# A change to a kernel

A Trainium2 kernel in raw Bass. Each change is traced through the code before it is run; then its result is given, and at the end why.

## The inputs

From the reference program:

~~~python
D_MODEL = 1024
BATCH = 1
SEQ = 1024
DEPTH = 1
CHUNK = 64
HEAD_DIM = 64
A_HEADS = 8
A_KV_HEADS = 2
A_GROUP = A_HEADS // A_KV_HEADS
WINDOW = 128
WINDOW_CHUNKS = WINDOW // CHUNK
BAND = WINDOW_CHUNKS * CHUNK
B_HEADS = 4
B_V_DIM = 2 * HEAD_DIM
Q_BLOCK = 128
A_Q = A_HEADS * HEAD_DIM
A_KV = A_KV_HEADS * HEAD_DIM
B_QK = B_HEADS * 2 * HEAD_DIM
B_V = B_HEADS * B_V_DIM
D_MIX = A_Q + B_V
D_IN = A_Q + 2 * A_KV + 2 * B_QK + B_V
SPLITS = [A_Q, A_Q + A_KV, A_Q + 2 * A_KV, A_Q + 2 * A_KV + B_QK, A_Q + 2 * A_KV + 2 * B_QK]
N_BUCKETS = 32
MAX_DISTANCE = 128
D_FF = 2816
CONV_WIDTH = 3
D_PLE = 256
NEG_INF = -1e30
EPS = 1e-6
kernel_name = 'hybrid_swa_sink_diffattn_convffn_block'
_drawn_inputs = setup_inputs
def setup_inputs(seed: int = 0) -> dict:
    key = jax.random.key(seed)
    ks = jax.random.split(key, 20)
    f32 = jnp.float32
    nrm = lambda k, shp, sc: jax.random.normal(k, shp, f32) * sc
    return {
        'x': nrm(ks[0], (BATCH, SEQ, D_MODEL), 1.0),
        'p': nrm(ks[1], (DEPTH, BATCH, SEQ, D_PLE), 1.0),
        'w_in': nrm(ks[2], (DEPTH, D_MODEL, D_IN), D_MODEL ** -0.5),
        'w_out': nrm(ks[3], (DEPTH, D_MIX, D_MODEL), D_MIX ** -0.5),
        'sinks': nrm(ks[4], (DEPTH, A_HEADS), 0.5),
        'lambda_q': nrm(ks[5], (DEPTH, 2, HEAD_DIM), 0.1),
        'lambda_k': nrm(ks[6], (DEPTH, 2, HEAD_DIM), 0.1),
        'subln_gain': 1.0 + nrm(ks[7], (DEPTH, B_V_DIM), 0.02),
        'rel_bias': nrm(ks[8], (N_BUCKETS, A_HEADS + B_HEADS), 0.5),
        'norm_mix': 1.0 + nrm(ks[9], (DEPTH, D_MODEL), 0.02),
        'norm_ffn': 1.0 + nrm(ks[10], (DEPTH, D_MODEL), 0.02),
        'norm_ple': 1.0 + nrm(ks[11], (DEPTH, D_MODEL), 0.02),
        'w_ffn_in': nrm(ks[12], (DEPTH, D_MODEL, 2 * D_FF), D_MODEL ** -0.5),
        'conv_w': nrm(ks[13], (DEPTH, CONV_WIDTH, D_FF), CONV_WIDTH ** -0.5),
        'conv_b': nrm(ks[14], (DEPTH, D_FF), 0.01),
        'w_ffn_out': nrm(ks[15], (DEPTH, D_FF, D_MODEL), D_FF ** -0.5),
        'w_ple': nrm(ks[16], (DEPTH, D_PLE, D_MODEL), D_PLE ** -0.5),
        'w_ple_gate': nrm(ks[17], (DEPTH, D_MODEL, D_MODEL), D_MODEL ** -0.5),
        'norm_final': 1.0 + nrm(ks[18], (D_MODEL,), 0.02),
    }
def setup_inputs(seed=0):
    import zlib
    import numpy as np
    out = dict(_drawn_inputs(seed))
    spreads = {}
    factors = {'sinks': 64.0,
     'subln_gain': 5.159,
     'norm_mix': 2.819,
     'norm_ffn': 4.352,
     'norm_ple': 64.0,
     'conv_b': 25.338,
     'norm_final': 8.444}
    for name, (base, spread) in spreads.items():
        noise = np.random.default_rng([zlib.crc32(name.encode()), seed]).standard_normal(out[name].shape)
        drawn = base * np.exp(spread * noise) if base else spread * noise
        out[name] = __import__('jax').numpy.asarray(drawn.astype(out[name].dtype))
    for name, factor in factors.items():
        out[name] = (out[name] * factor).astype(out[name].dtype)
    return out
~~~

## The kernel

This version passes the check below. Parts that the changes do not touch are left out, as marked.

~~~python
import math
from contextlib import ExitStack
import numpy as np
import concourse.bass as bass
from concourse import mybir
F32 = mybir.dt.float32
F32R = mybir.dt.float32r
ALU = mybir.AluOpType
ACT = mybir.ActivationFunctionType
AX = mybir.AxisListType
P = 128
D = 1024
SEQ = 1024
KD = D // P
NT = SEQ // P
CHUNK = 64
NCH = SEQ // CHUNK
HD = 64
# ... lines 19 to 26 left out
Q_SCALE = HD ** -0.5
QA0, KA0, VA0 = 0, 512, 640
QB0, KB0, VB0 = 768, 1280, 1792
HALF = 512
# ... lines 31 to 48 left out
def build(nc, x, p, w_in, w_out, sinks, lambda_q, lambda_k, subln_gain, rel_bias, norm_mix, norm_ffn,
          norm_ple, w_ffn_in, conv_w, conv_b, w_ffn_out, w_ple, w_ple_gate, norm_final, onehot,
          out, bias_rows, mix_a, mix_b):
    ctx = ExitStack()
    early = ExitStack()
    attn = ExitStack()
    late = ExitStack()
    def sb(stack, name, shape, dt=F32):
        return stack.enter_context(nc.sbuf_tensor(name, shape, dt))
# ... lines 58 to 61 left out
    first = ExitStack()
    act_t = sb(first, "act_t", [P, 2, KD, SEQ], F32R)
    first.close()
    act_f = sb(ctx, "act_f", [P, 2 * KD * SEQ])
# ... lines 66 to 68 left out
    ps = ctx.enter_context(nc.psum_tensor("ps", [P, 8, HALF], F32))
    psf = ps[:, :, :].rearrange("p b n -> p (b n)")
    k_a = sb(attn, "k_a", [P, 2, SEQ], F32R)
    v_a = sb(attn, "v_a", [P, 2 * NT, 2, P], F32R)
    w_raw = sb(attn, "w_raw", [P, KD, P])
    wq = sb(attn, "wq", [P, 12 * D], F32R)
    w_sl = wq[:, 0:4 * D].rearrange("p (s l k n) -> p s l k n", s=2, l=2, k=KD)
    qk = wq[:, 4 * D:12 * D].rearrange("p (s u l n) -> p s u l n", s=2, u=2, l=2)
# ... lines 77 to 79 left out
    lamt = sb(attn, "lamt", [P, 8])
    farc = sb(attn, "farc", [P, BH])
    x_in = sb(early, "x_in", [P, 2, D])
    xs0 = sb(early, "xs0", [P, 2, D])
    g_mix = sb(early, "g_mix", [P, D])
    wv_raw = sb(early, "wv_raw", [P, 2, KD, P])
    prow = sb(early, "prow", [P, P])
    oneh = sb(early, "oneh", [NB, NREL])
    relb = sb(early, "relb", [NB, AH + BH])
    brow = sb(early, "brow", [AH + BH, NREL])
# ... lines 90 to 95 stand in the diff
    bias_a = sb(attn, "bias_a", [P, 2, 2, P])
    g_sub = sb(attn, "g_sub", [P, P])
    o_sb = sb(attn, "o_sb", [P, 2, P])
# ... lines 99 to 105 stand in the diff
    V_CUT = 3 * P
    raws = [wv_raw[:, 0], wv_raw[:, 1], w_raw[:, :, :],
            xs0[:, 1, :].rearrange("p (k n) -> p k n", k=KD), wv_raw[:, 0]]
    q_a = wq[:, 4 * D:12 * D].rearrange("p (s l c u q) -> p s l c u q", s=2, l=2, c=NCH, u=2)
    raw = sb(late, "raw", [P, 3, D])
    h = sb(late, "h", [P, NT, D])
    wbuf = sb(late, "wbuf", [P, 16 * D], F32R)
    xs = sb(late, "xs", [P, 2, D])
    g_ffn = sb(late, "g_ffn", [P, D])
    a_buf = sb(late, "a_buf", [P, D + 8])
    conv = sb(late, "conv", [P, D])
    gel = sb(late, "gel", [P, D])
    more = sb(late, "more", [P, 2 * D + HALF], F32R)
    late.close()
    other = ExitStack()
    raw_f = sb(other, "raw_f", [P, 3 * D])
# ... lines 122 to 125 left out
    other.close()
    def bits(ap):
        return ap.bitcast(F32)
    def wo(k, part):
        if k < 2:
            return act_t[:, part, 2 + k, :]
        at = {4: (0, 1), 5: (2, 3), 6: (4, 5), 2: (11, 12), 3: (13, 14), 7: (10, 15)}[k][part] * D
        return wbuf[:, at:at + D]
    HALF_X = slice(0, HALF), slice(HALF, SEQ)
# ... lines 135 to 143 left out
    def w_half(f, gate, half):
        return w_tile(f, gate)[:, HALF_X[half]]
# ... lines 146 to 173 left out
    x_blk = [[act_f[:, l * KD * SEQ + k * SEQ + HALF * hf:l * KD * SEQ + k * SEQ + HALF * (hf + 1)]
# ... lines 175 to 188 left out
    def wg_raw(r):
        return act_f[:, (KD + r) * SEQ:(KD + r + 1) * SEQ]
# ... lines 191 to 208 left out
    names = """a_stored ident_ready cols_in cols_t onehot_in brow_t brow_ready brow_out bias_in consts_in
    consts_ready consts_scaled gain_in sq0 ms0 pow0 xs0_ready tr0 xhi0 xlo0 wv_hi wv_lo vproj vhi vlo vshift
    w_loaded w_hi w_lo unit_done unit_hi unit_lo
    a_scores a_logits a_exp a_probs a_turned a_thi a_tlo a_pv a_ohi a_olo
# ... lines 213 to 219 left out
    S = type("S", (), sems)
# ... lines 221 to 223 left out
    raw_loaded = ring("raw_loaded", 3)
    b_stored = ring("b_stored", 2)
    x_again = ring("x_again", NT)
    tiles = [[(KA0, P)]]
    for s in range(2):
        for u in range(2):
            tiles.append([(QA0 + HD * (2 * s + u), HD), (QA0 + HD * (4 + 2 * s + u), HD)])
    for hh in range(BH):
        tiles.append([(QB0 + P * hh, P)])
# ... lines 233 to 242 stand in the diff
        return NA + 2 + n if n < HALVES - NA - 2 else None
    def turned_with(n):
        if n % NT == 0:
            return ()
        ms = (n - 5, n - 4) if n % NT == 1 else (n - 4,)
        return tuple(m for m in ms if 0 <= m < NBS)
    def y_bank(n, m):
        at = 5 * HALF + P * ((n - 1) % NT + 1 if n <= NBS else 0) + P * (m - turned_with(n)[0])
        return psf[:, at:at + P]
    C_ROWS = 2
    C_FROM = 22
    VIA_DRAM = 2 * NT
    def c_units(n):
# ... lines 256 to 262 left out
        return c % 2 if c > NBS - C_FROM else 0
    O_ROWS = (4, 5, 6, 2, 3, 7)
    WO_ORDER = (0, 1) + O_ROWS
    WO_SPLITS = {20: (0,), 21: (1,), 25: (2,), 26: (3,), NBS + 1: (4,), NBS + 2: (5,), NBS + 3: (6,), NBS + 4: (7,)}
    def mix_dst(m, part):
        hh, i = m // NT, m % NT
        if m < VIA_DRAM:
            return mst[:, m % 2, part, 0:P]
        return act_t[:, part, 4 + hh, i * P:(i + 1) * P]
# ... lines 272 to 278 stand in the diff
            return k_a[:, part, sl]
        st, u = (j - 1) // 2, (j - 1) % 2
        if st < 2:
            return q_a[:, st, part, NCH // 2 * half:NCH // 2 * (half + 1), u, :]
        return qk[:, st % 2, u, part, sl]
    def unit_src(u):
        src = ps[:, unit_bank(u), :]
        return src.rearrange("p (c q) -> p c q", q=CHUNK) if 1 <= u // 2 <= 4 else src
    def unit_scale(j):
        if j == 0 or (j > 4 and j % 2 == 0):
            return None
        return Q_SCALE if j <= 4 else -Q_SCALE
    def far_view(w):
        return psf[:, HALF:5 * HALF].rearrange("p (m x) -> p m x", m=2)[:, :, 0:w]
    def unit_bank(u):
        return u % 2 if u < FIRST_UNITS else 0
# ... lines 295 to 300 left out
    def _(sp):
# ... lines 302 to 317 left out
        for j in range(2):
            sp.dma_start(lqk[:, j], row(lambda_q[j], HD)).then_inc(S.consts_in, 16)
            sp.dma_start(lqk[:, 2 + j], row(lambda_k[j], HD)).then_inc(S.consts_in, 16)
# ... lines 321 to 323 left out
        def load_w(j):
            if j == 0:
                sp.wait_ge(S.wv_lo, 3)
            else:
                sp.wait_ge(S.w_lo, j)
            at = 0
            for c, n in tiles[j]:
                sp.dma_start(w_raw[:, :, at:at + n], w_in_v[:, :, c:c + n]).then_inc(S.w_loaded, 16)
                at += n
        for t in range(2, NT):
            sp.wait_ge(S.xs0_ready, t - 1)
            sp.dma_start(x_in[:, t % 2, :], x[t * P:(t + 1) * P, :]).then_inc(x_loaded[t % 2], 16)
            if t == 2:
                load_w(0)
        sp.wait_ge(S.brow_ready, 1)
        sp.dma_start(bias_rows, bass.AP(brow[:, :].tensor, brow[:, :].offset,
                                        [list(brow[:, :].ap[0]), [0, P], [1, NREL]])).then_inc(S.brow_out, 16)
        load_w(1)
        load_w(2)
# ... lines 343 to 351 left out
                         ).then_inc(S.bias_in, 16)
        for s in range(2):
            for g in range(2):
                for hh in range(2):
                    sp.dma_start(bias_a[HD * hh:HD * hh + HD, s, g, :],
                                 bass.AP(bias_rows.tensor, (4 * g + 2 * s + hh) * pitch + REL0 - HD,
                                         [[NREL - 1, HD], [1, P]])).then_inc(S.bias_in, 16)
        sp.dma_start(g_sub[:, :], row(subln_gain, P)).then_inc(S.bias_in, 16)
        sp.wait_ge(S.vlo, NT)
        sp.wait_ge(S.vhi, NT)
        sp.dma_start(bits(v_a[HD:P, NT:2 * NT]), bits(v_a[0:HD, 0:NT])).then_inc(S.vshift, 16)
        sp.dma_start(bits(v_a[0:HD, NT + 1:2 * NT]), bits(v_a[HD:P, 0:NT - 1])).then_inc(S.vshift, 16)
        for j in range(3, 6):
# ... lines 365 to 371 stand in the diff
                load_w(10)
        def mix_a_back(kt, done):
            g, st = kt // 2, kt % 2
            for l in range(2):
                for e in range(2):
                    at = P * (2 * g + e)
                    sp.dma_start(bits(act_t[HD * e:HD * e + HD, l, kt, :]).rearrange("d (t q) -> d t q", q=P),
                                 mix_a[st * NT:(st + 1) * NT, :, l, at:at + P].rearrange("t d q -> d t q")
                                 ).then_inc(done, 16)
        def mix_b_back(hh, done):
            for l in range(2):
                sp.dma_start(bits(act_t[:, l, 4 + hh, :]).rearrange("d (i q) -> d i q", q=P),
                             mix_b[hh * NT:(hh + 1) * NT, :, l, :].rearrange("i d q -> d i q")).then_inc(done, 16)
        def residual(t):
            sp.dma_start(h[:, t, :], x[t * P:(t + 1) * P, :]).then_inc(x_again[t], 16)
        def load_wo(j):
            k = WO_ORDER[j]
            if j >= 3:
                sp.wait_ge(S.wo_lo, j - 2)
            sp.dma_start(raw[:, j % 3, :], w_out[k * P:(k + 1) * P, :]).then_inc(raw_loaded[j % 3], 16)
        for n in range(VIA_DRAM):
            sp.wait_ge(S.b_ylo, n + 1)
            sp.dma_start(mix_b[n], bits(mst[:, n % 2])).then_inc(b_stored[n % 2], 16)
# ... lines 395 to 401 stand in the diff
        sp.wait_ge(S.unit_done, NUNIT)
        mix_a_back(0, S.mix_c)
        mix_a_back(1, S.mix_c)
        sp.wait_ge(S.w_lo, NTILE)
        residual(0)
        residual(1)
        sp.wait_ge(b_stored[0], 16 * (VIA_DRAM // 2))
        sp.wait_ge(b_stored[1], 16 * (VIA_DRAM // 2))
        mix_b_back(0, S.mix_45)
# ... lines 411 to 432 left out
        def store_u(f):
# ... lines 434 to 439 left out
            else:
                sp.wait_ge(S.u_st, 112 * q + 16)
                sp.dma_start(u_ops[1, q], u_buf(f)[:, 0:HALF]).then_inc(S.u_st, 16)
                sp.dma_start(u_ops[6, q], u_buf(f)[:, HALF:SEQ]).then_inc(S.u_st, 16)
# ... lines 444 to 471 left out
        def load_b(n, q):
# ... lines 473 to 475 left out
            half = n % 2 if n <= 2 else n - 3
            sp.dma_start(res[n][q], w_ffn_out[f * P:(f + 1) * P, HALF * (1 - half if n <= 2 else half):
                                              HALF * (2 - half if n <= 2 else half + 1)]).then_inc(wv_loaded[q], 16)
# ... lines 479 to 552 left out
    def _(pool):
# ... lines 554 to 568 left out
        for n in range(NBS):
            o, st = o_t[:, :], 16 + 3 * (n % 2)
# ... lines 571 to 575 left out
            link(nc.gpsimd.tensor_scalar(stat[:, st + 1:st + 2], stat[:, st:st + 1], 1.0 / P, EPS, ALU.mult, ALU.add))
            link(nc.gpsimd.tensor_tensor(stat[:, st + 2:st + 3], stat[:, st + 1:st + 2], stat[:, 63:64], ALU.pow))
            if n == 0:
                pool.wait_ge(S.consts_scaled, 1)
            link(nc.gpsimd.tensor_scalar(o, o, stat[:, st + 2:st + 3], None, ALU.mult))
# ... lines 581 to 620 left out
        def su(f):
# ... lines 622 to 624 left out
            if f % 2 == 0:
                if q >= 1:
                    pool.wait_ge(S.u_st, 112 * q)
                minus(su_buf(3), a0[:, 0:HALF], a0[:, HALF:SEQ], S.su)
# ... lines 629 to 631 left out
            plus(su_buf(1), a0[:, HALF:SEQ], a1[:, HALF:SEQ], S.su)
# ... lines 633 to 667 left out
    def _(act):
        def copy(dst, src, done, scale=1.0):
            nc.scalar.activation(dst, src, ACT.Copy, scale=scale).then_inc(done, 1)
        def square(src, junk, acc, done):
            nc.scalar.activation(junk, src, ACT.Square, accum_out=acc).then_inc(done, 1)
        def split_v(r):
            act.wait_ge(wv_loaded[r], 16)
            copy(wv[:, 0, :, P * r:P * r + P], raws[r], S.wv_hi)
        def split_w(j):
            act.wait_ge(S.w_loaded, w_count[j])
# ... lines 678 to 684 stand in the diff
                act.wait_ge(x_loaded[t % 2], 16 * (t // 2 + 1))
                if t == 1:
                    act.wait_ge(S.wv_lo, 4)
                if t >= 2:
                    act.wait_ge(S.tr0, t - 1)
                square(x_in[:, t % 2, :], xs0[:, t % 2, :], stat[:, 56 + t % 2:57 + t % 2], S.sq0)
            if t == 0:
                for r in range(4):
                    split_v(r)
                act.wait_ge(S.cols_t, 1)
                copy(cols[:, :], ps[:, 7, 0:4 * NF], S.act_self)
                act.wait_ge(S.brow_t, 1)
                copy(brow[:, :], ps[0:AH + BH, 6, 0:NREL], S.brow_ready)
# ... lines 698 to 701 left out
            if 1 <= t <= NT:
                act.wait_ge(S.tr0, t)
                b = 2 * ((t - 1) % 2)
                copy(act_t[:, 0, :, (t - 1) * P:t * P], ps[:, b:b + 2, :].rearrange("p b (k n) -> p (b k) n", k=4),
                     S.xhi0)
            if t >= 2:
                u = t - 2
                act.wait_ge(S.vproj, u + 1)
                nc.scalar.activation(v_b[:, u, 0:3, 0:P], ps[:, 4 + u % 2, 0:V_CUT].rearrange("p (h n) -> p h n", h=3),
                                     ACT.Copy)
# ... lines 712 to 718 stand in the diff
        act.wait_ge(S.consts_ready, 1)
# ... lines 720 to 730 stand in the diff
            pr, w = n % 2, P * (n % NT + 1)
            o = 32 + 16 * pr
# ... lines 733 to 738 stand in the diff
                nc.scalar.activation(e_t[:, pr, m, 0:w], psf[:, at:at + w], ACT.Exp, scale=-1.0,
                                     bias=small[:, o + 2 + m:o + 3 + m],
                                     accum_out=small[:, o + 8 + m:o + 9 + m]).then_inc(S.b_exp, 1)
        def wo_hi(x):
            act.wait_ge(raw_loaded[x % 3], 16 * (x // 3 + 1))
            if x == 0:
                act.wait_ge(S.unit_done, NUNIT)
            if x == 2:
                act.wait_ge(S.b_scores, 2 * (NBS - NT))
            if x == 4:
                act.wait_ge(S.b_scores, 2 * NBS)
            if x == 5:
                act.wait_ge(S.b_pv, NBS)
            copy(wo(WO_ORDER[x], 0), raw[:, x % 3, :], S.wo_hi)
        def fill_hi(part):
# ... lines 754 to 771 stand in the diff
                    k0 = first_key(n, j % 2)
                    ex = e_a(n)[:, P * j + k0:P * (j + 1)]
                    nc.scalar.activation(ex, ex, ACT.Exp, bias=small[:, o + 4 + j:o + 5 + j],
                                         accum_out=small[:, o + 12 + j:o + 13 + j])
                nc.scalar.activation(small[:, o + 16:o + 20], small[:, o + 8:o + 12], ACT.Exp).then_inc(S.a_exp, 1)
            fill_hi(a_fill(n))
            if NA <= n < NA + 2:
                b_exps(n - NA)
        def pending_w(n):
            part = b_fill(n - 1) if n >= 1 else None
            if part is not None and part % 2 == 1:
                after_unit(FIRST_UNITS + part // 2)
        for n in range(NBS + 5):
            if 2 <= n <= NBS + 1:
                act.wait_ge(S.b_turned, n - 1)
            for m in turned_with(n - 1):
                act.wait_ge(S.b_yturned, turned_with(n - 1)[-1] + 1)
                if 2 <= m < VIA_DRAM:
                    act.wait_ge(b_stored[m % 2], 16 * (m // 2))
                if m == VIA_DRAM:
                    act.wait_ge(S.unit_done, NUNIT)
                copy(mix_dst(m, 0), y_bank(n - 1, m), S.b_yhi)
            if 2 <= n <= NBS + 1:
                m = n - 2
                w = P * (m % NT + 1)
# ... lines 797 to 804 stand in the diff
                act.wait_ge(S.b_pv, m + 1)
                if m >= 1:
                    act.wait_ge(S.b_sq, m)
                act.wait_ge(S.b_diff, m + 1)
                col = 4 * (m % 4)
                nc.scalar.activation(o_sb[:, :, :], ps[:, 7, 0:2 * P].rearrange("p (a q) -> p a q", a=2), ACT.Copy,
                                     scale=small[:, col:col + 1]).then_inc(S.b_part, 1)
            pending_w(n)
            for x in WO_SPLITS.get(n, ()):
# ... lines 814 to 816 left out
            part = b_fill(n)
            if part is not None and part % 2 == 1:
                unit_hi(FIRST_UNITS + part // 2)
# ... lines 820 to 823 left out
        def op_hi(k):
# ... lines 825 to 866 left out
            copy(op(k)[:, 0, :], src, S.op_hi)
        def x_hi(g, j):
# ... lines 869 to 871 left out
            if g <= 2:
                t = j + 4 * (g - 1)
                copy(act_t[:, 0, :, t * P:(t + 1) * P], src.rearrange("p b (k n) -> p (b k) n", k=4), S.xhi1)
            elif g == 3:
                act.wait_ge(x_again[j], 32)
                act.wait_ge(x_again[j + 4], 32)
                copy(hx[:, :, 0:HALF].rearrange("p (u j) n -> p u j n", u=2)[:, :, j, :], src, S.xhi1)
            else:
                copy(t4x[:, j, 0:HALF], ps[:, b, :], S.xhi1)
# ... lines 881 to 902 left out
        def p1_out(f):
# ... lines 904 to 907 left out
            copy(p1_buf, ps[:, bank_of[1], :], S.p1_out)
        def tap0(f):
            act.wait_ge(S.c12, f + 1)
            nc.scalar.activation(conv[:, :], a_buf[:, 0:SEQ], ACT.Identity, scale=cols[:, f:f + 1],
# ... lines 912 to 955 left out
        def wg_split(r):
# ... lines 957 to 959 left out
            copy(act_t[:, 0, r, :], wg_raw(r), S.wg_hi)
        def wp_split(k):
            act.wait_ge(S.wp_in, 16 * KP)
            act.wait_ge(S.prod, NPROD + NSTEP)
            copy(wp[:, 0, k, :], wp_raw(k), S.wg_hi)
# ... lines 965 to 969 left out
        def ple_hi(t):
# ... lines 971 to 975 left out
            copy(pt[:, t % 2, 0, :], ps[:, 5 if t < 2 else 2, 0:DPLE], S.xhi2)
# ... lines 977 to 1009 left out
    def _(dve):
# ... lines 1011 to 1015 left out
        def low(dst, src, hi, done, scale=None):
            if scale is None:
                ins = nc.vector.tensor_tensor(dst, src, hi.bitcast(F32), ALU.subtract)
            else:
                ins = nc.vector.scalar_tensor_tensor(out=dst, in0=src, scalar=scale, in1=hi.bitcast(F32),
                                                     op0=ALU.mult, op1=ALU.subtract)
            if done is not None:
                ins.then_inc(done, 1)
            return ins
        def mean_eps(src, dst, width, done):
            nc.vector.tensor_scalar(dst, src, 1.0 / width, EPS, ALU.mult, ALU.add).then_inc(done, 1)
        def split_v(r):
            dve.wait_ge(S.wv_hi, r + 1)
            dst = wv[:, :, :, P * r:P * r + P]
            low(dst[:, 1], raws[r], dst[:, 0], S.wv_lo)
        def split_w(j):
            dve.wait_ge(S.w_hi, j + 1)
            low(w_sl[:, j % 2, 1], w_raw[:, :, :], w_sl[:, j % 2, 0], S.w_lo)
        for t in range(NT + 2):
# ... lines 1035 to 1052 left out
            if 1 <= t <= NT:
                dve.wait_ge(S.xhi0, t)
                b = 2 * ((t - 1) % 2)
                sl = slice((t - 1) * P, t * P)
                low(act_t[:, 1, :, sl], ps[:, b:b + 2, :].rearrange("p b (k n) -> p (b k) n", k=4),
                    act_t[:, 0, :, sl], S.xlo0)
            if t >= 2:
                u = t - 2
                dve.wait_ge(S.vhi, u + 1)
                low(v_b[:, u, 0:3, P:2 * P], ps[:, 4 + u % 2, 0:V_CUT].rearrange("p (h n) -> p h n", h=3),
                    v_b[:, u, 0:3, 0:P], None)
                low(v_b[:, u, 3, P:2 * P], ps[:, 6 + u % 2, 0:P], v_b[:, u, 3, 0:P], None)
                low(v_a[:, u, 1, :], ps[:, 6 + u % 2, P:2 * P], v_a[:, u, 0, :], S.vlo)
        dve.wait_ge(S.consts_in, 16 * 6)
        for j in range(2):
            nc.vector.tensor_tensor(lqk[:, j], lqk[:, j], lqk[:, 2 + j], ALU.mult).then_inc(S.dve_self, 1)
        self_n[0] += 2
        dve.wait_ge(S.dve_self, self_n[0])
        for j in range(2):
            nc.vector.reduce_sum(lamt[:, j:j + 1], lqk[:, j], AX.X)
        for e in range(2):
            rows = slice(HD * e, HD * e + HD)
            link(nc.vector.tensor_copy(
                sinkt[rows, 0:4].rearrange("p (s g) -> p s g", s=2),
# ... lines 1077 to 1094 stand in the diff
        link(nc.vector.tensor_tensor(lamt[:, 4:5], lamt[:, 3:4], lamt[:, 2:3], ALU.subtract))
        link(nc.vector.tensor_scalar(lamt[:, 5:6], lamt[:, 4:5], -LAMBDA_INIT, None, ALU.add))
        dve.wait_ge(S.bias_in, 16 * (BH + 8 + 1))
        link(nc.vector.tensor_scalar(g_sub[:, :], g_sub[:, :], 1.0 - LAMBDA_INIT, None, ALU.mult))
        for hb in range(BH):
            ins = nc.vector.tensor_scalar(bias_b[:, hb, :], bias_b[:, hb, :], farc[:, hb:hb + 1], -1.0,
                                          ALU.subtract, ALU.mult)
        link(ins)
        nc.vector.memset(bias_b[0:HD, :, P + HD:2 * P], MASKED).then_inc(S.consts_scaled, 1)
        dve.wait_ge(S.consts_scaled, 1)
# ... lines 1105 to 1119 left out
        def b_logits(n):
# ... lines 1121 to 1124 left out
            for m in range(2):
                at = HALF * (1 + 2 * m)
                dve.wait_ge(S.b_scores, 2 * n + m + 1)
                if w > nw:
                    link(nc.vector.tensor_reduce(small[:, o + m:o + m + 1], psf[:, at:at + w - nw], axis=AX.X, op=ALU.min))
                near = psf[:, at + w - nw:at + w]
# ... lines 1131 to 1134 left out
        def wo_low(x):
            dve.wait_ge(S.wo_hi, x + 1)
            low(wo(WO_ORDER[x], 1), raw[:, x % 3, :], wo(WO_ORDER[x], 0), S.wo_lo)
        def c_add(c):
            sl = slice(HALF * (c % 2), HALF * (c % 2 + 1))
            dve.wait_ge(x_again[c // 2], 16)
            dve.wait_ge(S.c_done, c + 1)
            nc.vector.tensor_tensor(h[:, c // 2, sl], ps[:, c_bank(c), :], h[:, c // 2, sl], ALU.add).then_inc(S.c_added, 1)
        def fill_lo(part):
# ... lines 1144 to 1152 stand in the diff
                    dve.wait_ge(S.a_turned, n - 2)
                for j in range(4):
                    g, c = j // 2, j % 2
                    k0 = first_key(n, c)
                    ins = nc.vector.tensor_tensor_reduce(
                        out=e_a(n)[:, P * j + k0:P * (j + 1)],
                        in0=ps[:, 1 + 2 * (n % 2) + g, P * c + k0:P * (c + 1)],
                        in1=bias_a[:, s, g, k0:P], scale=1.0, scalar=LOWEST, op0=ALU.add, op1=ALU.max,
                        accum_out=small[:, o + j:o + j + 1])
                    if k0:
                        nc.vector.memset(e_a(n)[:, P * j:P * j + k0], 0.0)
                link(ins)
                sink = [sinkt[:, 4 * x + 2 * s:4 * x + 2 * s + 2].unsqueeze(2).to_broadcast([P, 2, 2]) for x in range(2)]
                mx, neg, dif = (small[:, o + 4 * x:o + 4 * x + 4].rearrange("p (g c) -> p g c", g=2) for x in range(3))
# ... lines 1167 to 1180 stand in the diff
                dve.wait_ge(S.a_exp, m + 1)
                link(nc.vector.tensor_tensor(small[:, o + 20:o + 24], small[:, o + 12:o + 16], small[:, o + 16:o + 20],
                                             ALU.add))
                link(nc.vector.reciprocal(small[:, o + 24:o + 28], small[:, o + 20:o + 24]))
                ex = e_a(m).rearrange("p (j k) -> p j k", j=4)
                nc.vector.tensor_tensor(ex, ex, small[:, o + 24:o + 28].unsqueeze(2).to_broadcast([P, 4, P]),
                                        ALU.mult).then_inc(S.a_probs, 1)
            fill_lo(a_fill(n))
            if n == NA:
                b_logits(0)
            if n == NA + 1:
                b_diffs(0)
                b_logits(1)
        def pending_w(n):
            part = b_fill(n - 1) if n >= 1 else None
            if part is not None and part % 2 == 1:
                after_unit(FIRST_UNITS + part // 2)
        for n in range(NBS + 5):
            if 2 <= n <= NBS:
                b_diffs(n - 1)
            if 2 <= n <= NBS + 1:
# ... lines 1202 to 1204 left out
                low(a_t[:, 1, 0:w], psf[:, 5 * HALF:5 * HALF + w], a_t[:, 0, 0:w], S.b_tlo)
            for m in turned_with(n - 1):
                dve.wait_ge(S.b_yhi, turned_with(n - 1)[-1] + 1)
                low(mix_dst(m, 1), y_bank(n - 1, m), mix_dst(m, 0), S.b_ylo)
# ... lines 1209 to 1211 left out
            part = b_fill(n)
            if part is not None and part % 2 == 1:
                unit_lo(FIRST_UNITS + part // 2)
# ... lines 1215 to 1230 left out
        def op_lo(k):
# ... lines 1232 to 1245 left out
            low(op(k)[:, 1, :], src, op(k)[:, 0, :], S.op_lo)
        def x_lo(g, j):
# ... lines 1248 to 1250 left out
            if g <= 2:
                sl = slice((j + 4 * (g - 1)) * P, (j + 4 * (g - 1) + 1) * P)
                low(act_t[:, 1, :, sl], src.rearrange("p b (k n) -> p (b k) n", k=4), act_t[:, 0, :, sl], S.xlo1)
            elif g == 3:
                dst = hx[:, :, :].rearrange("p (u j) n -> p u j n", u=2)[:, :, j, :]
                low(dst[:, :, HALF:D], src, dst[:, :, 0:HALF], S.xlo1)
            else:
                low(t4x[:, j, HALF:D], ps[:, b, :], t4x[:, j, 0:HALF], S.xlo1)
# ... lines 1259 to 1309 left out
        def u4_c22(f):
# ... lines 1311 to 1317 left out
            nc.vector.tensor_tensor(u_buf(f)[:, HALF:SEQ], ps[:, bank_of[5], :], u3_buf, ALU.add).then_inc(S.c22, 1)
# ... lines 1319 to 1328 left out
        def c12(f):
# ... lines 1330 to 1333 left out
            nc.vector.tensor_tensor(a_buf[:, 2 + HALF:2 + SEQ], ps[:, bank_of[3], :], u2_buf, ALU.add).then_inc(S.c12, 1)
        def taps(f):
# ... lines 1336 to 1338 left out
            link(nc.vector.scalar_tensor_tensor(out=conv[:, :], in0=a_buf[:, 1:1 + SEQ], scalar=tap(1), in1=conv[:, :],
                                                op0=ALU.mult, op1=ALU.add))
            nc.vector.scalar_tensor_tensor(out=conv[:, :], in0=a_buf[:, 2:2 + SEQ], scalar=tap(2), in1=conv[:, :],
# ... lines 1342 to 1415 left out
        def ple_lo(t):
            dve.wait_ge(S.xhi2, t + 1)
            b = 3 if t < 2 else 0
            low(ut[:, t % 2, 1, :], ps[:, b:b + 2, :].rearrange("p b n -> p (b n)"), ut[:, t % 2, 0, :], None)
            low(pt[:, t % 2, 1, :], ps[:, 5 if t < 2 else 2, 0:DPLE], pt[:, t % 2, 0, :], S.xlo2)
        for s in range(NSTEP):
# ... lines 1422 to 1434 left out
            if r == 5 and 1 <= q <= KD:
                dve.wait_ge(S.wg_hi, q)
                low(act_t[:, 1, q - 1, :], wg_raw(q - 1), act_t[:, 0, q - 1, :], S.wg_lo)
# ... lines 1438 to 1446 left out
        for k in range(KP):
            dve.wait_ge(S.wg_hi, KD + k + 1)
            low(wp[:, 1, k, :], wp_raw(k), wp[:, 0, k, :], S.wg_lo)
# ... lines 1450 to 1472 left out
    def _(pe):
        def mm(dst, lhs, rhs, start, stop):
            return nc.tensor.matmul(dst, lhs, rhs, start=start, stop=stop)
# ... lines 1476 to 1479 left out
        mm(ps[0:AH + BH, 6, 0:NREL], relb[:, :], oneh[:, :], True, True).then_inc(S.brow_t, 1)
# ... lines 1481 to 1485 left out
        for t in range(NT + 1):
# ... lines 1487 to 1491 left out
            if t >= 1:
# ... lines 1493 to 1496 left out
                    pe.wait_ge(S.brow_ready, 1)
                    pe.wait_ge(S.act_self, 1)
                if u >= 2:
                    pe.wait_ge(S.vlo, u - 1)
                for k in range(KD):
                    for n, (a, b) in enumerate(SPLIT3):
                        st, en = k == 0 and n == 0, k == KD - 1 and n == 2
                        lhs = act_t[:, a, k, u * P:(u + 1) * P]
                        mm(ps[:, 4 + u % 2, 0:V_CUT], lhs, wv[:, b, k, 0:V_CUT], st, en)
# ... lines 1506 to 1512 stand in the diff
                    pe.wait_ge(S.xlo0, NT)
                if u < FIRST_UNITS:
                    if u >= 2:
                        pe.wait_ge(S.unit_lo, u - 1)
                else:
                    pe.wait_ge(S.unit_lo, u)
            for k in range(KD) if part is None else range(KD // 2 * part, KD // 2 * (part + 1)):
                for n, (a, b) in enumerate(SPLIT3):
                    ins = mm(ps[:, unit_bank(u), :], w_sl[:, j % 2, a, k, :],
                             act_t[:, b, k, HALF * half:HALF * (half + 1)],
                             k == 0 and n == 0, k == KD - 1 and n == 2)
            if part != 0:
                ins.then_inc(S.unit_done, 1)
        def c_unit(c):
            t, half = c // 2, c % 2
            if c == 0:
                pe.wait_ge(S.wo_lo, C_ROWS)
                pe.wait_ge(S.mix_c, 16 * 4 * C_ROWS)
                pe.wait_ge(S.unit_lo, NUNIT)
            elif c == NBS - C_FROM + 1:
                pe.wait_ge(S.b_exp, 2 * NBS)
            else:
                pe.wait_ge(S.c_added, c - 1 if c_bank(c - 1) != c_bank(c) else c)
            for k in range(C_ROWS):
                for n, (a, b) in enumerate(SPLIT3):
# ... lines 1538 to 1549 stand in the diff
            if n == 0:
                pe.wait_ge(S.a_logits, NA)
            if i == 0:
                pe.wait_ge(S.unit_lo, 14 + 4 * hb)
            if n >= 1:
                pe.wait_ge(S.b_exp, 2 * n)
            for kc in range(0, w, HALF):
                ke = min(w, kc + HALF)
                for z, (a, b) in enumerate(SPLIT3):
                    for m in range(2):
                        rows = slice(HD * m, HD * m + HD)
                        at = HALF * (1 + 2 * m)
                        ins = mm(psf[:, at + kc:at + ke], qk[rows, hb % 2, 0, a, i * P:(i + 1) * P],
                                 qk[rows, hb % 2, 1, b, kc:ke], z == 0, z == 2)
                        if ke == w and z == 2:
# ... lines 1565 to 1574 stand in the diff
                    k0 = first_key(n, c)
                    for m, (a, b) in enumerate(SPLIT3):
                        for g in range(2):
                            rows = slice(HD * g, HD * g + HD)
                            ins = mm(ps[:, 1 + 2 * (n % 2) + g, P * c + k0:P * (c + 1)],
# ... lines 1580 to 1602 stand in the diff
                pe.wait_ge(S.a_probs, m + 1)
                if m >= 1:
                    pe.wait_ge(S.a_tlo, m)
                for j in range(4):
                    ins = nc.tensor.transpose(ps[:, 5, P * j:P * (j + 1)], e_a(m)[:, P * j:P * (j + 1)],
                                              ident[:, :])
                ins.then_inc(S.a_turned, 1)
            if NA <= n < NA + 2:
                b_score(n - NA)
            if a_fill(n) is not None:
                unit(FIRST_UNITS + a_fill(n) // 2, a_fill(n) % 2)
# ... lines 1614 to 1619 left out
        for n in range(NBS + 2):
            if 2 <= n < NBS:
                b_score(n)
            if b_fill(n) is not None:
                unit(FIRST_UNITS + b_fill(n) // 2, b_fill(n) % 2)
# ... lines 1625 to 1637 left out
            if 2 <= n <= NBS + 1:
                m = n - 2
                hb, nk = m // NT, m % NT + 1
                if m == 0:
                    pe.wait_ge(S.a_olo, NA)
# ... lines 1643 to 1645 left out
                for k in range(nk):
                    mm(ps[:, 7, 0:2 * P], a_t[:, 0, k * P:(k + 1) * P], v_b[:, k, hb, :], k == 0, False)
                    ins = mm(ps[:, 7, 0:P], a_t[:, 1, k * P:(k + 1) * P], v_b[:, k, hb, 0:P], False, k == nk - 1)
                ins.then_inc(S.b_pv, 1)
        def oproj(i, rows):
            t = O_TILE[i]
            for k in rows:
# ... lines 1653 to 1656 left out
                for n, (a, b) in enumerate(SPLIT3):
                    for half in range(2):
                        ins = mm(ps[:, 2 * (i % 2) + half, :], act_t[:, a, k, t * P:(t + 1) * P],
                                 wo(k, b)[:, HALF * half:HALF * (half + 1)],
                                 k == O_ROWS[0] and n == 0, k == O_ROWS[-1] and n == 2)
            if rows[-1] == O_ROWS[-1]:
# ... lines 1663 to 1673 left out
        for rows in (O_ROWS[2:3], O_ROWS[3:5]):
            oproj(0, rows)
            oproj(1, rows)
# ... lines 1677 to 1721 left out
        x_b22 = [[act_t[:, b, 4 + k, HALF:SEQ] for k in range(4)] for b in range(2)]
        x_t1 = [[act_t[:, b, k, HALF:SEQ] for k in range(4)] for b in range(2)]
# ... lines 1724 to 1726 left out
        def product(n, f, x):
# ... lines 1728 to 1732 left out
            for k in range(4):
                for z, (a, b) in enumerate(SPLIT3):
                    ins = mm(dst, op(i)[:, a, k * P:(k + 1) * P], x[b][k], k == 0 and z == 0,
# ... lines 1736 to 1793 left out
        def step(r, q):
# ... lines 1795 to 1806 left out
            for j in range(4):
                for z, (a, b) in enumerate(SPLIT3):
                    ins = mm(ps[:, banks(r)[j], :], u[:, a, j * P:(j + 1) * P], w[:, b, :],
# ... lines 1810 to 1828 left out
        for t in range(NT):
# ... lines 1830 to 1834 left out
            for k in range(KD):
                if t == 0:
                    pe.wait_ge(S.wg_lo, k + 1)
                for n, (a, b) in enumerate(SPLIT3):
                    for half in range(2):
                        ins = mm(ps[:, 3 + half, :], ut[:, t % 2, a, k * P:(k + 1) * P],
                                 act_t[:, b, k, HALF * half:HALF * (half + 1)],
# ... lines 1842 to 1851 left out
            for k in range(KP):
                for n, (a, b) in enumerate(SPLIT3):
                    for half in range(2):
                        ins = mm(ps[:, 5 + half, :], pt[:, t % 2, a, k * P:(k + 1) * P],
                                 wp[:, b, k, HALF * half:HALF * (half + 1)],
                                 k == 0 and n == 0, k == KP - 1 and n == 2)
            ins.then_inc(S.pp_done, 1)
    ctx.close()
_INS = ['x', 'p', 'w_in', 'w_out', 'sinks', 'lambda_q', 'lambda_k', 'subln_gain', 'rel_bias', 'norm_mix',
        'norm_ffn', 'norm_ple', 'w_ffn_in', 'conv_w', 'conv_b', 'w_ffn_out', 'w_ple', 'w_ple_gate', 'norm_final']
def kernel(**inputs):
# ... lines 1863 to 1877 left out
    args.append(nc.dram_tensor("out_0", (SEQ, D), F32, kind="ExternalOutput").ap())
    args.append(nc.dram_tensor("bias_rows", (AH + BH, P, NREL), F32).ap())
    args.append(nc.dram_tensor("mix_a", (2 * NT, HD, 2, HALF), F32).ap())
# ... lines 1881 to 1883 left out
    return r.results[0]["out_0"].reshape(1, SEQ, D)
~~~

## The check

Each version is built for the chip and then run in the instruction-level simulator with its race detector on. The run must end, and the outputs must be finite and agree with the reference within bounds. A version can fail by a data race, a semaphore race, a deadlock, NaN or inf, wrong values, a read of memory that it has not written, or a refusal by the build. The simulator fills memory that was never written with NaN and refuses most reads of bytes that still belong to an earlier tile.

## Change 1, to the kernel above

~~~diff
--- before.py
+++ after.py
@@ -90,6 +90,9 @@
     lqk = sb(early, "lqk", [P, 4, HD])
     sink_row = sb(early, "sink_row", [P, AH])
     early.close()
+    by_type = ExitStack()
+    e_r = sb(by_type, "e_r", [P, 2, 2, SEQ], F32R)
+    by_type.close()
     e_t = sb(attn, "e_t", [P, 2, 2, SEQ])
     a_t = sb(attn, "a_t", [P, 2, SEQ], F32R)
     bias_b = sb(attn, "bias_b", [P, BH, 2 * P])
@@ -99,7 +102,7 @@
     o_t = sb(attn, "o_t", [P, P])
     mst = sb(attn, "mst", [P, 2, 2, P], F32R)
     attn.close()
-    mst_a = a_t[:, :, HALF:2 * HALF]
+    mst_a = e_r[:, :, :, 2 * P:HALF]
     y_t = [bias_a[:, 0, 0, :], bias_a[:, 0, 1, :]]
     sq_out = bias_a[:, 1, 0, :]
     wv = wq[:, 2 * D:12 * D].rearrange("p (l k n) -> p l k n", l=2, k=KD)
@@ -233,10 +236,15 @@
         tiles.append([(KB0 + P * hh, P)])
     NTILE = len(tiles)
     NUNIT = 2 * NTILE
-    FIRST_UNITS = 7
+    FIRST_UNITS = 8
+    UNITS = [0, 1, 2, 3, 4, 5, 6, 8, 7, 9] + list(range(10, NUNIT))
     w_count = np.cumsum([16 * len(t) for t in tiles]).tolist()
     NA, NBS = 2 * NT, BH * NT
     HALVES = 2 * (NUNIT - FIRST_UNITS)
+    def a_cols(n):
+        return slice(HALF * (n % 2), HALF * (n % 2 + 1))
+    def a_src(n):
+        return ps[0:HD, 6:8, 2 * P * (n % 2):2 * P * (n % 2 + 1)]
     def a_fill(n):
         return n if n < NA + 2 else None
     def b_fill(n):
@@ -272,7 +280,7 @@
     def e_a(n):
         return e_t[:, n % 3 // 2, n % 3 % 2, HALF:2 * HALF]
     def first_key(n, c):
-        return HD if n % NT == 0 and c == 0 else 0
+        return HD if n // 2 == 0 and c == 0 else 0
     def tile_dst(j, half, part):
         sl = slice(HALF * half, HALF * (half + 1))
         if j == 0:
@@ -365,7 +373,8 @@
             load_w(j)
         for n in range(NA):
             sp.wait_ge(S.a_olo, n + 1)
-            sp.dma_start(mix_a[n], bits(mst_a[0:HD])).then_inc(S.a_stored, 16)
+            sp.dma_start(mix_a[n % 2 * NT + n // 2].rearrange("d l (g x) -> d l g x", g=2), bits(mst_a[0:HD])
+                         ).then_inc(S.a_stored, 16)
             if n % 4 == 0:
                 load_w(6 + n // 4)
             if n == NA - 1:
@@ -395,7 +404,7 @@
             if n in (0, 4):
                 load_w(11 + n // 4)
             if n == 10:
-                sp.wait_ge(S.a_pv, NA)
+                sp.wait_ge(S.a_pv, NT)
                 sp.wait_ge(S.a_stored, 16 * NA)
                 for j in range(3):
                     load_wo(j)
@@ -678,7 +687,7 @@
             if j == 1:
                 act.wait_ge(S.vproj, NT)
             if j >= 2:
-                act.wait_ge(S.unit_done, 2 * (j - 1))
+                act.wait_ge(S.unit_done, 9 if j == 5 else 2 * (j - 1))
             copy(w_sl[:, j % 2, 0], w_raw[:, :, :], S.w_hi)
         for t in range(NT + 2):
             if t < NT:
@@ -712,7 +721,7 @@
                 nc.scalar.activation(v_b[:, u, 3, 0:P], ps[:, 6 + u % 2, 0:P], ACT.Copy)
                 copy(v_a[:, u, 0, :], ps[:, 6 + u % 2, P:2 * P], S.vhi)
         def unit_hi(u):
-            j, half = u // 2, u % 2
+            j, half = UNITS[u] // 2, UNITS[u] % 2
             act.wait_ge(S.unit_done, u + 1)
             copy(tile_dst(j, half, 0), unit_src(u), S.unit_hi, unit_scale(j) or 1.0)
         split_w(1)
@@ -720,11 +729,11 @@
         nc.scalar.activation(lamt[:, 2:4], lamt[:, 0:2], ACT.Exp).then_inc(S.act_self, 1)
         for u in range(FIRST_UNITS):
             unit_hi(u)
-            if u % 2 == 1:
+            if u in (1, 3, 5):
                 split_w((u + 3) // 2)
         next_w = [5]
         def after_unit(u):
-            if u % 2 == 1 and next_w[0] < NTILE:
+            if (u == FIRST_UNITS or u % 2 == 1) and next_w[0] < NTILE:
                 split_w(next_w[0])
                 next_w[0] += 1
         def b_exps(n):
@@ -733,6 +742,8 @@
             if n >= 2:
                 act.wait_ge(S.b_diff, n - 1)
                 act.wait_ge(S.b_turned, n - 1)
+            if n == 2:
+                act.wait_ge(S.a_stored, 16 * NA)
             for m in range(2):
                 at = HALF * (1 + 2 * m)
                 act.wait_ge(S.b_max, 2 * n + m + 1)
@@ -754,18 +765,20 @@
             if part is not None and part % 2 == 1:
                 unit_hi(FIRST_UNITS + part // 2)
                 after_unit(FIRST_UNITS + part // 2)
-        for n in range(NA + 3):
+        for n in range(NA + 4):
             o = 32 * (n % 2)
-            if n >= 3:
-                m = n - 3
-                act.wait_ge(S.a_pv, m + 1)
+            if n >= 4:
+                m = n - 4
+                act.wait_ge(S.a_pv, m // 2 + 1)
                 if m >= 1:
                     act.wait_ge(S.a_stored, 16 * m)
-                copy(mst_a[0:HD, 0, :], ps[0:HD, 6 + m % 2, :], S.a_ohi)
+                copy(mst_a[0:HD, 0], a_src(m), S.a_ohi)
             if 2 <= n <= NA + 1:
                 m = n - 2
                 act.wait_ge(S.a_turned, m + 1)
-                copy(a_t[:, 0, 0:HALF], ps[:, 5, :], S.a_thi)
+                if m >= 2:
+                    act.wait_ge(S.a_pv, m // 2)
+                copy(a_t[:, 0, a_cols(m)], ps[:, 5, :], S.a_thi)
             if n < NA:
                 act.wait_ge(S.a_logits, n + 1)
                 for j in range(4):
@@ -797,8 +810,8 @@
                 act.wait_ge(S.b_turned, m + 1)
                 if m >= 1:
                     act.wait_ge(S.b_pv, m)
-                if m == 4:
-                    act.wait_ge(S.a_stored, 16 * NA)
+                if m == 0:
+                    act.wait_ge(S.a_pv, NT)
                 copy(a_t[:, 0, 0:w], psf[:, 5 * HALF:5 * HALF + w], S.b_thi)
             if 3 <= n <= NBS + 2:
                 m = n - 3
@@ -1077,18 +1090,18 @@
                 sink_row[rows, :].rearrange("p (g s e) -> p s g e", g=2, s=2)[:, :, :, e]))
         nc.vector.tensor_scalar(sinkt[:, 4:8], sinkt[:, 0:4], -1.0, None, ALU.mult).then_inc(S.consts_ready, 1)
         def unit_lo(u):
-            j, half = u // 2, u % 2
+            j, half = UNITS[u] // 2, UNITS[u] % 2
             dve.wait_ge(S.unit_hi, u + 1)
             low(tile_dst(j, half, 1), unit_src(u), tile_dst(j, half, 0), S.unit_lo,
                 unit_scale(j))
         split_w(1)
         for u in range(FIRST_UNITS):
             unit_lo(u)
-            if u % 2 == 1:
+            if u in (1, 3, 5):
                 split_w((u + 3) // 2)
         next_w = [5]
         def after_unit(u):
-            if u % 2 == 1 and next_w[0] < NTILE:
+            if (u == FIRST_UNITS or u % 2 == 1) and next_w[0] < NTILE:
                 split_w(next_w[0])
                 next_w[0] += 1
         dve.wait_ge(S.act_self, 2)
@@ -1144,9 +1157,9 @@
             if part is not None and part % 2 == 1:
                 unit_lo(FIRST_UNITS + part // 2)
                 after_unit(FIRST_UNITS + part // 2)
-        for n in range(NA + 3):
+        for n in range(NA + 4):
             if n < NA:
-                s = n // NT
+                s = n % 2
                 o = 32 * (n % 2)
                 dve.wait_ge(S.a_scores, n + 1)
                 if n >= 3:
@@ -1167,14 +1180,14 @@
                 link(nc.vector.scalar_tensor_tensor(out=neg, in0=mx, scalar=-1.0, in1=sink[1], op0=ALU.mult,
                                                     op1=ALU.min))
                 nc.vector.tensor_tensor(dif, neg, sink[0], ALU.add).then_inc(S.a_logits, 1)
-            if n >= 3:
-                m = n - 3
+            if n >= 4:
+                m = n - 4
                 dve.wait_ge(S.a_ohi, m + 1)
-                low(mst_a[0:HD, 1, :], ps[0:HD, 6 + m % 2, :], mst_a[0:HD, 0, :], S.a_olo)
+                low(mst_a[0:HD, 1], a_src(m), mst_a[0:HD, 0], S.a_olo)
             if 2 <= n <= NA + 1:
                 m = n - 2
                 dve.wait_ge(S.a_thi, m + 1)
-                low(a_t[:, 1, 0:HALF], ps[:, 5, :], a_t[:, 0, 0:HALF], S.a_tlo)
+                low(a_t[:, 1, a_cols(m)], ps[:, 5, :], a_t[:, 0, a_cols(m)], S.a_tlo)
             if 1 <= n <= NA:
                 m = n - 1
                 o = 32 * (m % 2)
@@ -1506,7 +1519,7 @@
                         ins = mm(ps[:, 6 + u % 2, 0:2 * P], lhs, wv[:, b, k, V_CUT:], st, en)
                 ins.then_inc(S.vproj, 1)
         def unit(u, part=None):
-            j, half = u // 2, u % 2
+            j, half = UNITS[u] // 2, UNITS[u] % 2
             if part != 1:
                 pe.wait_ge(S.w_lo, j + 1)
                 if u == 0:
@@ -1538,12 +1551,12 @@
                     ins = mm(ps[:, c_bank(c), :], act_t[:, a, k, t * P:(t + 1) * P],
                              wo(k, b)[:, HALF * half:HALF * (half + 1)], k == 0 and n == 0, k == C_ROWS - 1 and n == 2)
             ins.then_inc(S.c_done, 1)
-        def a_out(m, g, c):
-            return ps[0:HD, 6 + m % 2, 2 * P * g:2 * P * (g + 1)].rearrange("d (e c q) -> d e c q", e=2, c=2)[:, :, c, :]
+        def a_out(g, c):
+            return ps[0:HD, 6 + g, :].rearrange("d (s e c q) -> d s e c q", s=2, e=2, c=2)[:, :, :, c, :]
         for u in range(FIRST_UNITS):
             unit(u)
         pe.wait_ge(S.vlo, NT)
-        pe.wait_ge(S.unit_lo, 6)
+        pe.wait_ge(S.unit_lo, 8)
         def b_score(n):
             hb, i = n // NT, n % NT
             w = P * (i + 1)
@@ -1565,10 +1578,10 @@
                             ins.then_inc(S.b_scores, 1)
         for n in range(NA + 3):
             if n < NA:
-                s, t = n // NT, n % NT
+                s, t = n % 2, n // 2
                 if n >= 2:
                     pe.wait_ge(S.a_logits, n - 1)
-                if t == 0 and s == 1:
+                if t == NT // 2 and s == 0:
                     pe.wait_ge(S.unit_lo, 10)
                 for c in range(2):
                     ch = 2 * t + c
@@ -1580,23 +1593,24 @@
                                      q_a[rows, s, a, ch, :, :].rearrange("p u q -> p (u q)"),
                                      k_a[rows, b, (ch - 1) * CHUNK + k0:(ch + 1) * CHUNK], m == 0, m == 2)
                 ins.then_inc(S.a_scores, 1)
-            if n >= 3:
-                m = n - 3
-                pe.wait_ge(S.a_tlo, m + 1)
-                if m >= 2:
-                    pe.wait_ge(S.a_olo, m - 1)
-                if m == 0:
+            if n >= 4 and n % 2 == 0:
+                t = n // 2 - 2
+                pe.wait_ge(S.a_tlo, 2 * t + 2)
+                if t >= 1:
+                    pe.wait_ge(S.a_olo, 2 * t)
+                if t == 0:
                     pe.wait_ge(S.vshift, 32)
                 for g in range(2):
                     for c in range(2):
                         at = P * (2 * g + c)
-                        if first_key(m, c):
+                        if first_key(2 * t, c):
                             kr, vt = slice(HD, P), NT
                         else:
-                            kr, vt = slice(0, P), (m % NT if c else NT + m % NT)
+                            kr, vt = slice(0, P), (t if c else NT + t)
                         for z, (a, b) in enumerate(SPLIT3):
-                            ins = mm(a_out(m, g, c), v_a[kr, vt, a, HD * g:HD * g + HD],
-                                     a_t[kr, b, at:at + P], z == 0, z == 2)
+                            rhs = a_t[kr, b, :].rearrange("k (s x) -> k s x", s=2)[:, :, at:at + P]
+                            ins = mm(a_out(g, c), v_a[kr, vt, a, HD * g:HD * g + HD],
+                                     rhs.rearrange("k s (e q) -> k s e q", e=2), z == 0, z == 2)
                 ins.then_inc(S.a_pv, 1)
             if 2 <= n <= NA + 1:
                 m = n - 2
~~~

### Trace

1. Hunks in order.
- `e_r` is an F32R alias of the space where `e_t` is then placed. `mst_a` moves from `a_t` columns 512:1024 to `e_r[:, :, :, 256:512]`.
- `FIRST_UNITS` goes from 7 to 8. `UNITS` swaps positions 7 and 8. `a_cols` and `a_src` (banks 6:8) are new.
- `first_key` tests `n // 2`, since the A order becomes s = n % 2, t = n // 2.
- SP: the `mix_a` index and view change, and the `a_pv` wait goes from NA to NT.
- ACT: `split_w(5)` waits `unit_done` 9. Splits in the first loop follow u in (1, 3, 5), and `after_unit` also fires at u = 8. `b_exps(2)` waits `a_stored`. The A loop has NA + 4 trips, with output at m = n - 4, and `a_t` alternates halves. The B copy at m = 0 waits `a_pv` NT.
- DVE: the same unit mapping, split schedule, m = n - 4 and `a_cols`.
- PE: units go through `UNITS`, the wait is `unit_lo` 8, PV runs once per pair of n, and the new `a_out` spans both s.

2. Aliased staging. `e_r` and `e_t` have the same shape and four-byte elements, and `by_type` is closed before `e_t` opens, so space does not grow. `e_a(n)` uses columns 512:1024 of each slot, while `mst_a` uses 256:512. Can B exponentials overwrite it? `b_exps(0)` has w = 128 and `b_exps(1)` has w = 256, both below column 256. At n = 2, w = 384 would enter the staging area, and `act.wait_ge(S.a_stored, 16 * NA)` stands before it. That overlap is closed.

3. Shapes. `mst_a[0:HD]` is [64, 2, 2, 256]. `mix_a[i]` is (64, 2, 512), viewed as d l g x = [64, 2, 2, 256], which is equal. `mst_a[0:HD, 0]` and `a_src(m)` are both [64, 2, 256]. `a_out(g, c)` is [64, 2, 2, 64], and the moving view s e q is [k, 2, 2, 64], so 256 columns go into one bank. Partitions stay in dim 0. The operands agree.

4. Unit order and banks. Positions 0..6 are units 0..6. Position 7 is unit 8 (j = 4, half 0), position 8 is unit 7 (j = 3, half 1), and position 9 is unit 9 (j = 4, half 1). `unit_src` tests `1 <= u // 2 <= 4`: position 7 gives 3 and position 8 gives 4, so both use the q layout that j = 4 and j = 3 need. Position 7 uses bank 1, which scores n = 0 also use, and `pe.wait_ge(S.unit_lo, 8)` closes that. Scores for t < 4 need only the half-0 tiles, all within the first eight positions. At t = 4, s = 0, the wait for `unit_lo` 10 covers positions 8 and 9.

5. Weight slots. Tile 5 overwrites slot 1, last used by tile 3 at positions 6 and 8. The ninth `unit_done` is position 8, so the value 9 is right. Tile 6 overwrites slot 0, used by tile 4 at positions 7 and 9. `2 * (j - 1)` = 10 covers that. Tile 4 overwrites tile 2's slot after `unit_done` 6, also right. There is no overwrite hazard.

6. When are the splits reached? The first loop does tiles 2, 3 and 4 after u = 1, 3 and 5. Position 7 needs `w_lo` >= 5, which `split_w(4)` supplies. `next_w` starts at 5. In the A loop, part n belongs to position 8 + n // 2.
- n = 1: `unit_hi(8)`, `after_unit(8)`, so `split_w(5)`. SP issues `load_w(5)` after `w_lo` 5, before its A store loop. This proceeds.
- n = 3: `unit_hi(9)`, `after_unit(9)`. 9 is odd and `next_w` is 6, so `split_w(6)` executes `act.wait_ge(S.w_loaded, w_count[6])`.
Who loads tile 6 by then?

7. SP's printed order is `for j in range(3, 6):` with `load_w(j)`, then for n = 0 `sp.wait_ge(S.a_olo, n + 1)`, the store, and `if n % 4 == 0: load_w(6 + n // 4)`. So tile 6 is requested only after `a_olo` reaches 1. Loads 0..5 bring `w_loaded` only to `w_count[5]`, and `w_count` is a cumulative sum, so `w_count[6]` needs tile 6's DMA.

8. Who raises `a_olo` to 1? On DVE it is `low(mst_a[0:HD, 1], a_src(m), ...)` under `if n >= 4`, m = n - 4, so trip n = 4. It first waits `a_ohi` 1, which ACT raises under its own `if n >= 4`, also trip 4. ACT is still in `fill_hi(a_fill(3))` of trip 3, where it waits for `w_loaded`. The cycle is: ACT (trip 3) waits for tile 6; SP waits for `a_olo` 1; DVE needs `a_ohi` 1; ACT would issue that in trip 4. DVE itself is also held in trip 3: its `split_w(6)` waits `w_hi` 7, which ACT never gives.

9. Does the same arithmetic close on the old code? With `FIRST_UNITS` = 7, parts 0..1 are unit 7, parts 2..3 unit 8 (even, no split) and parts 4..5 unit 9, so `split_w(6)` came at trip 5. Output m = 0 came at trip 3. The old distance was two trips in the right direction. The new code moved the split two trips earlier and the output one trip later, which inverts the order.

10. Does anything stop trip 3 from being reached? PE at n = 2 waits `a_logits` 1, and at n = 3 `a_logits` 2. DVE supplies these in trips 0 and 1. Transposes m = 0 and 1 need `a_probs`, given in trips 1 and 2, and `a_tlo` 1, given in DVE trip 2. Position 9 waits `unit_lo` 9 (from trip 1) and `w_lo` 5. All are met, so position 9 finishes and ACT arrives at the blocking wait. PE continues into trip 4: PV t = 0 needs `a_tlo` 2, which DVE gives in trip 3 before its fill. `a_pv` therefore reaches 1, but this does not release ACT, which is waiting on `w_loaded`.

11. Remaining places. PV t waits `a_tlo` 2t + 2 and `a_olo` 2t. `a_t` half m waits `a_pv` m // 2, so for m = 2 it waits for the first pair's read. The last PV is at n = 18, t = 7, and the last outputs are at n = 18 and 19, m = 14 and 15. The B copy waits `a_pv` 8 before it reuses `a_t`. No race is seen before or beside the blockage. The left-out lines 343 to 351 lie before the A loads, and the printed `load_w` calls are a consistent series 0..12 with tile 6 at n = 0.

12. Weighing. The cycle over `w_loaded`, `a_olo` and `a_ohi` depends only on program order in each queue, so it holds on every schedule. It comes at A trip 3, before any A output is stored. The staging alias, unit swap, slot waits and PV pairing all close. The forecast is a deadlock.

Verdict before the run: it deadlocks (chance of passing: 3 in 100).

### Result

The version deadlocked.

~~~text
DeadlockException: Deadlock detected!
simulate(): machine quiescent with 9 timeline(s) still parked — deadlock:
  Core 0: SP waits for DVE, DVE waits for ACT, ACT waits for SP.
  Core 0: SP is stuck at I-124 (DMACopy, kernel.py:376): a_olo (Sem141) is 0 and must be >= 1. DVE I-4259 (TensorTensor, kernel.py:1031) would add 1, but comes 12 instructions after I-4247, where DVE is stuck; 15 more instructions would add to it.
  Core 0: DVE is stuck at I-4247 (TensorTensor, kernel.py:1031): w_hi (Sem127) is 6 and must be >= 7. ACT I-1905 (Activation, kernel.py:679) would add 1, but comes 1 instruction after I-1904, where ACT is stuck; 6 more instructions would add to it.
  Core 0: ACT is stuck at I-1904 (EventSemaphore, just before kernel.py:679): w_loaded (Sem126) is 160 and must be >= 176. SP I-126 (DMACopy, kernel.py:339) would add 16, but comes 1 instruction after I-124, where SP is stuck; 6 more instructions would add to it.
  Core 0: PL is stuck at I-945 (TensorTensor, kernel.py:583): b_part (Sem150) is 0 and must be >= 1. ACT I-2120 (Activation, kernel.py:823) would add 1, but comes 150 instructions after I-1904, where ACT is stuck; 31 more instructions would add to it.
  Core 0: PE is stuck at I-7863 (EventSemaphore, just before kernel.py:1621): a_probs (Sem135) is 3 and must be >= 4. DVE I-4267 (TensorTensor, kernel.py:1199) would add 1, but comes 16 inst
~~~

## Trying a fix

Steps 6 to 8 found it: `w_loaded` 160 below 176 is tile 6. Tiles 7 and 8 repeat the inversion. The `q_a` and `qk` overlap is also too early: position 10 overwrites chunks 8 to 11, position 19 overwrites queries of `b_score(6)`.

~~~diff
--- before.py
+++ after.py
@@ -110,5 +110,5 @@
     raws = [wv_raw[:, 0], wv_raw[:, 1], w_raw[:, :, :],
             xs0[:, 1, :].rearrange("p (k n) -> p k n", k=KD), wv_raw[:, 0]]
-    q_a = wq[:, 4 * D:12 * D].rearrange("p (s l c u q) -> p s l c u q", s=2, l=2, c=NCH, u=2)
+    q_a = wq[:, 4 * D:12 * D].rearrange("p (c s l u q) -> p s l c u q", s=2, l=2, c=NCH, u=2)
     raw = sb(late, "raw", [P, 3, D])
     h = sb(late, "h", [P, NT, D])
@@ -247,7 +247,7 @@
         return ps[0:HD, 6:8, 2 * P * (n % 2):2 * P * (n % 2 + 1)]
     def a_fill(n):
-        return n if n < NA + 2 else None
+        return n if n < NA else None
     def b_fill(n):
-        return NA + 2 + n if n < HALVES - NA - 2 else None
+        return NA + n if n < HALVES - NA else None
     def turned_with(n):
         if n % NT == 0:
@@ -370,5 +370,5 @@
         sp.dma_start(bits(v_a[HD:P, NT:2 * NT]), bits(v_a[0:HD, 0:NT])).then_inc(S.vshift, 16)
         sp.dma_start(bits(v_a[0:HD, NT + 1:2 * NT]), bits(v_a[HD:P, 0:NT - 1])).then_inc(S.vshift, 16)
-        for j in range(3, 6):
+        for j in range(3, 7):
             load_w(j)
         for n in range(NA):
@@ -377,7 +377,5 @@
                          ).then_inc(S.a_stored, 16)
             if n % 4 == 0:
-                load_w(6 + n // 4)
-            if n == NA - 1:
-                load_w(10)
+                load_w(7 + n // 4)
         def mix_a_back(kt, done):
             g, st = kt // 2, kt % 2
~~~

Tile 6 loads before the stores; tiles 7 to 10 follow outputs 0, 4, 8 and 12, at trips 4, 8, 12 and 16, before splits at 7, 11, 15 and B trip 4. Chunk-major `q_a` lets positions 10 to 16 write only scored chunks. Sixteen A fills put position 16 at B trip 0 again, so B queries outlive their scores. Space is unchanged. The risk is a left-out line tied to the old layout or fill count. Chance of passing: 80 in 100.

The patched version passed the check.

The run confirms that the patched version passes; it was not run on a chip. The patch cures the deadlock: each load now waits only for work that ACT and DVE have in program order before that tile's split. Tile 9 had the same inversion, trip 16 against split 15, and its load is moved too. The `q_a` layout and the fill counts went in together with the loads, so no run proves either alone. Given up are the unit fills in A trips 16 and 17, which move into the B loop.

## Why change 1 failed

A queue that runs strictly in order may wait for a load only if nothing that the load's issuer still waits for depends on a later instruction of that same queue. The rule comes from the waits in the code. In the passing kernel `FIRST_UNITS = 7` put `split_w(6)` at trip 5, and `if n >= 3` put the first output at trip 3, so the output came first; change 1 made these trips 3 and 4.

The code shows a second fault: a tile may be written over aliased bytes only after their last read. With s = 0 and s = 1 taken in turn, s = 0 is read up to n = 14. Before the change its scores ended at n = 7, and unit 10 was finished in that same trip, after them.

A chip would be harmed too: the cycle is in the code's waits, and the Trainium skill's page on debugging hangs lists an unsatisfiable set of semaphore waits as a cause of hangs (not run).

The trace in hindsight. The forecast was right. Steps 6 to 8 decided it, and they hold.

Step 11, "No race is seen before or beside the blockage", missed wrong data behind the deadlock. Tile 5 writes `qk[:, 0, 0]`, the bytes of the high part of the old `q_a` s = 0. Its unit 10, parts 4 and 5, falls in trip 5 and covers high-part chunks 0 to 3 and 8 to 11; scores n = 8 and 10 read the latter (not run).

The B loop had the same slip. Parts 22 and 23 finish position 19 in B trip 5, and it writes query columns 512:1024 of slot 0, which `b_score(6)` and `b_score(7)` still read (not run).

The patched version lacks both. Unit 10 still falls in trip 5, but in the chunk-major `q_a` it writes within columns 0 to 1535, chunks 0 to 2, already scored. With sixteen A fills, position 19 ends in B trip 7, after `b_score(7)`.

To carry over. When a change shifts pipeline trips or reorders a loop, recompute for each queue the trip that needs a load against the trip that releases its issuer. Then recheck which aliased bytes the new order still reads.
